# Earlier evacuation of the token-major value tile in the ScalarE head loop of the HGRN2 mixer

A Trainium2 kernel in raw Bass, reviewed for correctness before it was run.

## The reference

~~~python
import math
import jax, jax.numpy as jnp
from jax import lax
import numpy as np
D_MODEL = 1024
BATCH = 1
SEQ = 512
DEPTH = 1
HG_HEADS = 4
HG_KDIM = 128
HG_VDIM = 128
HG_WIDTH = HG_HEADS * HG_VDIM
HG_FDIM = HG_HEADS * HG_KDIM
HG_CHUNK = 64
ATT_HEADS = 4
ATT_HEAD_DIM = 128
ATT_WIDTH = ATT_HEADS * ATT_HEAD_DIM
IDX_HEADS = 8
IDX_DIM = 64
INDEX_TOPK_MAX = 256
QUERY_BLOCK = 128
D_MIX = HG_WIDTH + ATT_WIDTH
ROPE_THETA = 500000.0
ROPE_FRACTION = 4
D_FF = -(-8 * D_MODEL // (3 * 256)) * 256
N_MOD = 6
EPS = 1e-6
IN_SIZES = (HG_FDIM, HG_FDIM, HG_WIDTH, HG_WIDTH,
            ATT_WIDTH, ATT_WIDTH, ATT_WIDTH,
            IDX_HEADS * IDX_DIM, IDX_DIM, IDX_HEADS)
D_IN = sum(IN_SIZES)
kernel_name = "hymba_hgrn2_dsa_block"
def rmsnorm(x, gain):
    xf = x.astype(jnp.float32)
    y = xf * lax.rsqrt(jnp.mean(xf * xf, axis=-1, keepdims=True) + EPS)
    return (y * gain.astype(jnp.float32)).astype(x.dtype)
def layernorm(x, w, b):
    xf = x.astype(jnp.float32)
    mu = jnp.mean(xf, axis=-1, keepdims=True)
    var = jnp.mean(jnp.square(xf - mu), axis=-1, keepdims=True)
    y = (xf - mu) * lax.rsqrt(var + EPS)
    return (y * w.astype(jnp.float32) + b.astype(jnp.float32)).astype(x.dtype)
def partial_rope(x, positions):
    d = x.shape[-1]
    rot = d // ROPE_FRACTION
    half = rot // 2
    inv_freq = ROPE_THETA ** (-jnp.arange(half, dtype=jnp.float32) / half)
    ang = positions.astype(jnp.float32)[..., None] * inv_freq
    cos = jnp.cos(ang)[:, :, None, :]
    sin = jnp.sin(ang)[:, :, None, :]
    xf = x.astype(jnp.float32)
    x1, x2, xp = xf[..., :half], xf[..., half:rot], xf[..., rot:]
    out = jnp.concatenate([x1 * cos - x2 * sin, x2 * cos + x1 * sin, xp], axis=-1)
    return out.astype(x.dtype)
def hgrn2_mixer(q, f_raw, i, g_out, lower_bound, out_norm):
    B, T, _ = q.shape
    nc = T // HG_CHUNK
    dt = q.dtype
    qf = jax.nn.silu(q.astype(jnp.float32)) * HG_KDIM ** -0.5
    f = lower_bound + (1.0 - lower_bound) * jax.nn.sigmoid(f_raw.astype(jnp.float32))
    k = 1.0 - f
    logf = jnp.log(f)
    def chunks(a, d):
        return a.reshape(B, nc, HG_CHUNK, HG_HEADS, d).transpose(1, 0, 3, 2, 4)
    qc, kc = chunks(qf, HG_KDIM), chunks(k, HG_KDIM)
    gc = jnp.cumsum(chunks(logf, HG_KDIM), axis=3)
    vc = chunks(i.astype(jnp.float32), HG_VDIM)
    causal = jnp.tril(jnp.ones((HG_CHUNK, HG_CHUNK), dtype=bool))
    def step(S, inp):
        qb, kb, vb, gb = inp
        o_inter = jnp.einsum('bhtk,bhkv->bhtv', qb * jnp.exp(gb), S)
        diff = gb[:, :, :, None, :] - gb[:, :, None, :, :]
        decay = jnp.exp(jnp.where(causal[None, None, :, :, None], diff, -jnp.inf))
        A = jnp.einsum('bhtk,bhsk,bhtsk->bhts', qb, kb, decay)
        o_intra = jnp.einsum('bhts,bhsv->bhtv', A, vb)
        g_last = gb[:, :, -1]
        S_new = jnp.exp(g_last)[..., None] * S + jnp.einsum(
            'bhsk,bhsv->bhkv', kb * jnp.exp(g_last[:, :, None, :] - gb), vb)
        return S_new, o_inter + o_intra
    S0 = jnp.zeros((B, HG_HEADS, HG_KDIM, HG_VDIM), jnp.float32)
    _, o = lax.scan(step, S0, (qc, kc, vc, gc))
    o = o.transpose(1, 0, 3, 2, 4).reshape(B, T, HG_HEADS, HG_VDIM)
    o = o * lax.rsqrt(jnp.mean(o * o, axis=-1, keepdims=True) + EPS)
    o = o * out_norm.astype(jnp.float32).reshape(HG_HEADS, HG_VDIM)
    o = o.reshape(B, T, HG_WIDTH) * jax.nn.silu(g_out.astype(jnp.float32))
    return o.astype(dt)
def dsa_mixer(q, k, v, q_idx, k_idx, w_idx, positions, k_norm_w, k_norm_b):
    B, T, _ = q.shape
    topk = min(INDEX_TOPK_MAX, T // 4)
    nb = T // QUERY_BLOCK
    q = partial_rope(q.reshape(B, T, ATT_HEADS, ATT_HEAD_DIM), positions)
    k = partial_rope(k.reshape(B, T, ATT_HEADS, ATT_HEAD_DIM), positions)
    v = v.reshape(B, T, ATT_HEADS, ATT_HEAD_DIM)
    q_idx = partial_rope(q_idx.reshape(B, T, IDX_HEADS, IDX_DIM), positions)
    k_idx = layernorm(k_idx, k_norm_w, k_norm_b)
    k_idx = partial_rope(k_idx[:, :, None, :], positions)[:, :, 0, :]
    w_idx = w_idx * (IDX_HEADS ** -0.5 * IDX_DIM ** -0.5)
    key_pos = jnp.arange(T, dtype=jnp.int32)
    gather = jax.vmap(lambda a, ix: a[ix])
    scale = ATT_HEAD_DIM ** -0.5
    def to_blocks(a):
        return a.reshape(B, nb, QUERY_BLOCK, *a.shape[2:]).swapaxes(0, 1)
    def block(args):
        qi, wi, qb, tq = args
        s = jnp.einsum('bqhd,bsd->bqhs', qi, k_idx)
        score = jnp.einsum('bqh,bqhs->bqs', wi, jax.nn.relu(s)).astype(jnp.float32)
        score = jnp.where(key_pos[None, None, :] <= tq[None, :, None], score, -jnp.inf)
        _, idx = lax.top_k(score, topk)
        valid = idx <= tq[None, :, None]
        ks = gather(k, idx)
        vs = gather(v, idx)
        logits = jnp.einsum('bqhd,bqkhd->bhqk', qb, ks).astype(jnp.float32) * scale
        logits = jnp.where(valid[:, None], logits, -jnp.inf)
        p = jax.nn.softmax(logits, axis=-1).astype(vs.dtype)
        return jnp.einsum('bhqk,bqkhd->bqhd', p, vs)
    o = lax.map(block, (to_blocks(q_idx), to_blocks(w_idx), to_blocks(q),
                        key_pos.reshape(nb, QUERY_BLOCK)))
    return o.swapaxes(0, 1).reshape(B, T, ATT_WIDTH)
def setup_inputs(seed: int = 0) -> dict:
    key = jax.random.key(seed)
    ks = jax.random.split(key, 20)
    nrm = lambda k, shape, s: jax.random.normal(k, shape, jnp.float32) * s
    gain = lambda k, shape: 1.0 + 0.02 * jax.random.normal(k, shape, jnp.float32)
    x = nrm(ks[0], (BATCH, SEQ, D_MODEL), 1.0)
    c = nrm(ks[1], (BATCH, D_MODEL), 1.0)
    positions = (jnp.arange(SEQ, dtype=jnp.int32)[None, :]
                 + jax.random.randint(ks[2], (BATCH, 1), 0, 4096, dtype=jnp.int32))
    return {
        "x": x,
        "c": c,
        "positions": positions,
        "w_ada": nrm(ks[3], (DEPTH, D_MODEL, N_MOD * D_MODEL), 0.5 * D_MODEL ** -0.5),
        "b_ada": nrm(ks[4], (DEPTH, N_MOD * D_MODEL), 0.01),
        "norm_pre_mix": gain(ks[5], (DEPTH, D_MODEL)),
        "norm_post_mix": gain(ks[6], (DEPTH, D_MODEL)),
        "norm_pre_ffn": gain(ks[7], (DEPTH, D_MODEL)),
        "norm_post_ffn": gain(ks[8], (DEPTH, D_MODEL)),
        "w_in": nrm(ks[9], (DEPTH, D_MODEL, D_IN), D_MODEL ** -0.5),
        "hgrn_lower_bound": nrm(ks[10], (DEPTH + 1, HG_FDIM), 1.0),
        "hgrn_out_norm": gain(ks[11], (DEPTH, HG_WIDTH)),
        "idx_k_norm_w": gain(ks[12], (DEPTH, IDX_DIM)),
        "idx_k_norm_b": nrm(ks[13], (DEPTH, IDX_DIM), 0.02),
        "w_out": nrm(ks[14], (DEPTH, D_MIX, D_MODEL), D_MIX ** -0.5),
        "w_ffn_in": nrm(ks[15], (DEPTH, D_MODEL, 2 * D_FF), D_MODEL ** -0.5),
        "w_ffn_out": nrm(ks[16], (DEPTH, D_FF, D_MODEL), D_FF ** -0.5),
    }
def reference(x, c, positions, w_ada, b_ada, norm_pre_mix, norm_post_mix, norm_pre_ffn,
              norm_post_ffn, w_in, hgrn_lower_bound, hgrn_out_norm, idx_k_norm_w, idx_k_norm_b,
              w_out, w_ffn_in, w_ffn_out):
    split_points = np.cumsum(IN_SIZES)[:-1].tolist()
    lb_all = jnp.cumsum(jax.nn.softmax(hgrn_lower_bound.astype(jnp.float32), axis=0), axis=0)
    for layer in range(DEPTH):
        mod = jax.nn.silu(c) @ w_ada[layer] + b_ada[layer]
        sh_m, sc_m, gt_m, sh_f, sc_f, gt_f = [m[:, None, :] for m in jnp.split(mod, N_MOD, axis=-1)]
        h = rmsnorm(x, norm_pre_mix[layer]) * (1.0 + sc_m) + sh_m
        proj = h @ w_in[layer]
        (hq, hf, hi, hg, aq, ak, av, iq, ik, iw) = jnp.split(proj, split_points, axis=-1)
        o_hg = hgrn2_mixer(hq, hf, hi, hg, lb_all[layer], hgrn_out_norm[layer])
        o_att = dsa_mixer(aq, ak, av, iq, ik, iw, positions,
                          idx_k_norm_w[layer], idx_k_norm_b[layer])
        y = jnp.concatenate([o_hg, o_att], axis=-1) @ w_out[layer]
        x = x + gt_m * rmsnorm(y, norm_post_mix[layer])
        h = rmsnorm(x, norm_pre_ffn[layer]) * (1.0 + sc_f) + sh_f
        gate, up = jnp.split(h @ w_ffn_in[layer], 2, axis=-1)
        y = (jax.nn.silu(gate) * up) @ w_ffn_out[layer]
        x = x + gt_f * rmsnorm(y, norm_post_ffn[layer])
    return x
_drawn_inputs = setup_inputs
def setup_inputs(seed=0):
    import zlib
    import numpy as np
    out = dict(_drawn_inputs(seed))
    spreads = {}
    factors = {'b_ada': 3.092,
     'norm_pre_mix': 4.832,
     'norm_post_mix': 8.0,
     'norm_pre_ffn': 22.583,
     'norm_post_ffn': 35.699,
     'hgrn_out_norm': 8.0,
     'idx_k_norm_w': 8.0,
     'idx_k_norm_b': 8.0}
    for name, (base, spread) in spreads.items():
        noise = np.random.default_rng([zlib.crc32(name.encode()), seed]).standard_normal(out[name].shape)
        drawn = base * np.exp(spread * noise) if base else spread * noise
        out[name] = __import__('jax').numpy.asarray(drawn.astype(out[name].dtype))
    for name, factor in factors.items():
        out[name] = (out[name] * factor).astype(out[name].dtype)
    return out
~~~

## The kernel before

This version passed the check below.

Parts that the change does not touch are left out, as marked.

~~~python
from contextlib import ExitStack
import numpy as np
import concourse.bass as bass
from concourse import mybir
P = 128
D_MODEL = 1024
SEQ = 512
HG_HEADS = 4
ATT_HEADS = 4
HEAD = 128
IDX_HEADS = 8
IDX_DIM = 64
TOPK = min(256, SEQ // 4)
D_FF = -(-8 * D_MODEL // (3 * 256)) * 256
ROPE_THETA = 500000.0
EPS = 1e-6
KT = D_MODEL // P
TT = SEQ // P
FT = D_FF // P
COL_Q, COL_F, COL_I, COL_G = 0, 512, 1024, 1536
COL_AQ, COL_AK, COL_AV, COL_IQ, COL_IK = 2048, 2560, 3072, 3584, 4096
IK_COLS = IDX_DIM + IDX_HEADS
D_IN = COL_IK + IK_COLS
G_HG, G_ATT, G_OUT, G_FIN = 8, 24, 36, 44
PAIRS, FIRST_PAIR = FT // 2, 2
PLAIN = 2 * FIRST_PAIR
G_WIN = G_FIN + 2 * PLAIN
G_FOUT = G_WIN + 4 * (FT - PLAIN)
QUADS = (FT - 2) // 4
FOUT_OPS = ((1, 0), (1, 1), (1, 2), (5, 0), (1, 3), (5, 1), (1, 4), (5, 2), (6, 0), (5, 3), (6, 1), (5, 4), (6, 2),
            (4, 0), (6, 3), (4, 1), (6, 4), (4, 2), (2, 0), (4, 3), (2, 1), (4, 4), (3, 0), (3, 1), (3, 2), (3, 3),
            (7, 0), (3, 4), (7, 1), (7, 2), (7, 3), (7, 4), (2, 2), (2, 3), (2, 4))
FOUT_AT = {op: n for n, op in enumerate(FOUT_OPS)}
N_OPS = len(FOUT_OPS)
N_GROUPS = G_FOUT + N_OPS + 2
FOUT_BANKS = {1: (6, 7), 2: (6, 7), 5: (4, 5), 7: (4, 5), 6: (0, 1), 3: (0, 1), 4: (2, 3)}
OUT_BANKS = (6, 0, 7, 1, 2, 4, 3, 5)
ACT_PART = {1: 0, 3: 0, 6: 1, 7: 1, 2: 2, 4: 3}
ADD_TO = {1: (0, 1), 5: (1, 1), 6: (1, 0), 3: (0, 1)}
CHAIN = {1: 5, 5: 6, 6: 4, 3: 7}
LOAD_OF = {1: (0, 0), 2: (1, 0), 3: (1, 1)}
RAW_USES = (((1, 0), (5, 0), (6, 0), (4, 0), (3, 2), (7, 2)), ((1, 1), (5, 1), (6, 1), (4, 1), (3, 3), (7, 3)),
# ... lines 43 to 45 left out
RAW_OF = {use: raw for raw, uses in enumerate(RAW_USES) for use in uses}
ADDS = [op for op in FOUT_OPS if op[0] in CHAIN]
ADDED_AS = {(CHAIN[kind], q): n for n, (kind, q) in enumerate(ADDS)}
LOADED_AS = {use: 1 + n for uses in RAW_USES for n, use in enumerate(u for u in uses if u not in ADDED_AS)}
SUMS_AHEAD = {1: 0, 3: 1, 5: 2, 7: 3, 9: 4}
LAST_SUMS_AHEAD = {11: 0, 13: 1, 14: 2, 15: 3, 17: 4}
U_HG, U_ATT, U_OUT, U_FIN, U_FOUT = (2, 2, 2, 2), (6, 6, 6), (10, 10, 10, 6), (12, 12, 12, 8), (23, 23, 23, 19)
ADA_COLS = 512
START_ADA = KT
START_TILES = ((0,), (1,), (2, 3), (4, 5), (6, 7))
START_USED = (1, 2, 4, 6, 8)
SUM_LOADS, SUMS = 12, 24
IDX_COLS = IDX_HEADS * IDX_DIM + IK_COLS
IDX_ORDER = (4, 0, 1, 2, 3)
SCORE_ORDER = [(t, h + 4 * half + 2 * (n > 2)) for half in range(2)
               for n, t in enumerate((1, 2, 3, 1, 2, 3)) for h in range(2)]
SUM_AT = (0, 2, 1, 3)
HALF = SEQ // 2
QUART = KT * P // 2
LEVELS = 10
RUN_STEPS = (0, 7, 16, 23, 29, 31)
LAST_STEPS = (0, 7, 12, 16, 20, 23)
RUN_ROUNDS = ((0,), (1, 2, 3), (4, 5), (6, 7, 8), (9, 10, 11))
FIRST_ROUNDS = ((0, 1), (2, 3, 4), (5, 6, 7), (8, 9, 10), (11, 12, 13))
LAST_ROUNDS = ((0,), (1, 2), (3,), (4, 5, 6), (7, 8))
PARTNER_HEAD = [(r + 16) % 32 for r in range(32)]
PARTNER_IDX = [(r + 8) % 16 if r < 16 else r for r in range(32)]
ROUNDS = TOPK // 8
NEG = -1e30
TAKEN = -3e38
C_BADA, C_PRE_MIX, C_PRE_FFN, C_ONORM, C_LB = 0, 48, 56, 64, 68
N_PRM = 76
def tile_count(i, v, each, more):
    return i * (2 * each) + (each * (v - PLAIN) + more)
def build(nc, x, c, positions, w_ada, b_ada, norm_post_mix, norm_post_ffn, w_in, w_out, w_ffn_in, w_ffn_out, small_rows,
          small_cols, out):
    f32, f32r, u32, i32 = mybir.dt.float32, mybir.dt.float32r, mybir.dt.uint32, mybir.dt.int32
    ALU, ACT = mybir.AluOpType, mybir.ActivationFunctionType
    ds = bass.ds
    ctx = ExitStack()
    with ctx:
        def sb(name, cols, dt=f32, parts=P):
            return ctx.enter_context(nc.sbuf_tensor(name, [parts, cols], dt))
        def sem(name):
            return ctx.enter_context(nc.semaphore(name))
# ... lines 91 to 211 left out
        ps = [ctx.enter_context(nc.psum_tensor(f"ps{b}", [P, SEQ], f32)) for b in range(8)]
# ... lines 213 to 269 left out
        def _(sp):
# ... lines 271 to 421 left out
            def load_fout(use):
                raw = RAW_OF[use]
                if isinstance(use, int):
                    sp.dma_start(out_raw[raw], w_ffn_out[0][use * P:(use + 1) * P, :]).then_inc(raw_loaded[raw], 16)
                else:
# ... lines 427 to 447 left out
        def _(pool):
# ... lines 449 to 489 left out
            def weight_sums(i, v, last_two):
                gate_w, up_w = w_raw[2 * v], w_raw[2 * v + 1]
                if isinstance(i, int) and v == 0:
                    if not last_two:
                        pool.wait_ge(xs_ok, KT)
# ... lines 495 to 519 left out
        @block.scalar
        def _(sc):
            def split_hi(slot, use, free, n=1024):
                sc.wait_ge(w_loaded[slot], use * 16 + 16)
                if free is not None:
                    sc.wait_ge(group_done, free)
                sc.activation(w_hi[slot][:, 0:n], w_raw[slot][:, 0:n], ACT.Copy).then_inc(hi_ok, 1)
            def split_first_hi():
                sc.wait_ge(w_loaded[0], U_FIN[0] * 16 + 16)
                sc.wait_ge(gate_mm, 2)
                sc.activation(first_hi[:, :], w_raw[0][:, :], ACT.Copy).then_inc(hi_ok, 1)
            def split_second_hi():
                sc.wait_ge(w_loaded[1], U_FIN[1] * 16 + 16)
                sc.activation(second_hi[:, :], w_raw[1][:, :], ACT.Copy).then_inc(hi_ok, 1)
            sc.wait_ge(c_mm, 1)
            sc.wait_ge(const_step, 4)
            sc.activation(silu_pad[:, :].rearrange("p (k m) -> p k m", k=KT)[:, :, 0], ps[6][:, 0:KT],
                          ACT.Silu).then_inc(silu_ok, 1)
            def row_stats(seen, t):
                n = TT * seen + t
                if seen:
                    sc.wait_ge(res_ok, 2 * (t + 1))
                else:
                    sc.wait_ge(x_loaded[t], 16)
                if n:
                    sc.wait_ge(ss_ok, n)
                sc.activation(junk_rows if seen else junk_x, xr[:, t * D_MODEL:(t + 1) * D_MODEL], ACT.Square,
                              accum_out=ss[:, t:t + 1]).then_inc(ss_ok, 1)
                sc.wait_ge(ss_ok, n + 1)
                sc.activation(rstd[:, t:t + 1], ss[:, t:t + 1], ACT.Ln, scale=1.0 / D_MODEL,
                              bias=eps[:, :]).then_inc(ln_ok, 1)
                sc.wait_ge(ln_ok, n + 1)
                sc.activation(rstd[:, t:t + 1], rstd[:, t:t + 1], ACT.Exp, scale=-0.5).then_inc(rstd_ok, 1)
            def norm_hi(shift_at, scale_cols):
                def scaled(out, k):
                    return sc.activation(out, ps[k][:, :], ACT.Identity, scale=scale_cols[:, k:k + 1],
                                         bias=mod[:, shift_at + k:shift_at + k + 1])
                for k in range(0, KT, 2):
                    if k == 0:
                        sc.wait_ge(xt_mm, KT + 1)
                        scaled(h_hi[:, 0:SEQ], 0).then_inc(hhi_ok, 1)
                    else:
                        sc.wait_ge(xt_mm, KT + k + 2)
                        scaled(h32[k + 1], k + 1).then_inc(h32_odd, 1)
                        sc.wait_ge(h32_even, k // 2 + 1)
                        sc.activation(h_hi[:, k * SEQ:(k + 1) * SEQ], h32[k], ACT.Copy).then_inc(hhi_ok, 1)
                    sc.wait_ge(h32_odd, k // 2 + 1)
                    sc.activation(h_hi[:, (k + 1) * SEQ:(k + 2) * SEQ], h32[k + 1], ACT.Copy).then_inc(hhi_ok, 1)
            nc.scalar.preload_act_table_set("natural_log_exp_and_others")
            sc.wait_ge(const_step, 2)
            def copy_xt_low(t):
                sc.wait_ge(xt_mm, 2 * t + 1)
                sc.activation(xt.rearrange("p (k s) -> p k s", k=KT)[:, 0:4, t * P:(t + 1) * P],
                              ps[2 * (t % 3)][:, :].rearrange("p (k s) -> p k s", k=4), ACT.Copy).then_inc(xt_low, 1)
            row_stats(0, 0)
            row_stats(0, 1)
            row_stats(0, 2)
            row_stats(0, 3)
            copy_xt_low(0)
            copy_xt_low(1)
            copy_xt_low(2)
            copy_xt_low(3)
            def split_idx(k):
                split_hi(k % 4, k // 4, k - 3 if k >= 4 else None, IDX_COLS)
            def copy_rows(unit):
                n = 2 * P * len(START_TILES[unit])
                sc.wait_ge(ada_used, START_USED[unit])
                if unit:
                    sc.wait_ge(start_cols, unit)
                sc.activation(ada_rows[:, 0:n], ps[7][:, 0:n], ACT.Copy).then_inc(start_rows, 1)
            def split_h(k):
                sc.wait_ge(start_scale, 1 + [k in tiles for tiles in START_TILES].index(True))
                sc.activation(h_hi[:, k * SEQ:(k + 1) * SEQ], xt[:, k * SEQ:(k + 1) * SEQ], ACT.Identity,
                              scale=scale_mix[:, k:k + 1], bias=mod[:, k:k + 1]).then_inc(hhi_ok, 1)
            def sines(kind):
                for n in (2 * kind, 2 * kind + 1):
                    sc.wait_ge(ang_step, (25, 27, 12, 14)[n])
                    sc.activation((cos_h, sin_h, cos_i, sin_i)[n], ang[n], ACT.Sin).then_inc(sin_ok, 1)
            sc.wait_ge(xt_high, TT)
            copy_rows(0)
            split_idx(0)
            split_h(0)
            split_idx(1)
            copy_rows(1)
            split_h(1)
            for unit in (2, 3, 4):
                k = START_TILES[unit][0]
                split_idx(k)
                copy_rows(unit)
                split_h(k)
                split_idx(k + 1)
                split_h(k + 1)
                if unit == 3:
                    sines(1)
            nc.scalar.preload_act_table_set("natural_log_exp_and_others")
            split_hi(0, U_HG[0], G_HG - 3)
            split_hi(1, U_HG[1], G_HG - 2)
            def copy_idx(at):
                n = IDX_ORDER[at]
                rows = IK_COLS if n == 4 else P
                if n == IDX_ORDER[-1]:
                    sc.wait_ge(group_done, G_HG)
                else:
                    sc.wait_ge(idx_done, at + 1)
                sc.activation(ikw[0:rows, :] if n == 4 else iq[:, n * SEQ:(n + 1) * SEQ], ps[n][0:rows, :],
                              ACT.Copy).then_inc(idx_raw, 1)
            copy_idx(0)
            copy_idx(1)
            copy_idx(2)
            sc.wait_ge(ik_mm, 1)
            sc.activation(relu[0], ps[7][:, :], ACT.Square).then_inc(ik_act, 1)
            copy_idx(3)
            copy_idx(4)
            sc.wait_ge(wt_mm, 1)
            sc.activation(w_tok[:, :], ps[4][:, 0:IDX_HEADS * TT], ACT.Copy,
                          scale=float(IDX_HEADS ** -0.5 * IDX_DIM ** -0.5)).then_inc(wt_ok, 1)
            sc.wait_ge(ik_mm, 2)
            sc.activation(relu[1], ps[6][:, :], ACT.Ln, scale=1.0 / IDX_DIM, bias=eps[:, :]).then_inc(ik_act, 1)
            sc.wait_ge(ik_act, 2)
            sc.activation(relu[1], relu[1], ACT.Exp, scale=-0.5).then_inc(ik_act, 1)
            split_hi(2, U_HG[2], G_HG - 1)
            split_hi(3, U_HG[3], G_HG)
            def hg_f(hh):
                sc.wait_ge(group_done, hh * 4 + (G_HG + 1))
                if not (isinstance(hh, int) and hh == 0):
                    sc.wait_ge(lvl_mm, hh * LEVELS + (2 - LEVELS))
                sc.activation(f_, ps[1][:, :], ACT.Sigmoid).then_inc(f_sig, 1)
            def hg_q(hh):
                sc.wait_ge(group_done, hh * 4 + (G_HG + 2))
                sc.activation(q_silu, ps[0][:, :], ACT.Silu).then_inc(q_ok, 1)
            def hg_i(hh):
                sc.wait_ge(group_done, hh * 4 + (G_HG + 3))
                sc.activation(i_t, ps[1][:, :], ACT.Copy).then_inc(i_raw, 1)
                split_hi(0, hh + (U_HG[0] + 1), hh * 4 + (G_HG + 1))
            def hg_g(hh):
                sc.wait_ge(group_done, hh * 4 + (G_HG + 4))
                sc.activation(mix[:, ds(hh * SEQ, SEQ)], ps[0][:, :], ACT.Silu).then_inc(g_ok, 1)
            def hg_next_hi(hh):
                split_hi(1, hh + (U_HG[1] + 1), hh * 4 + (G_HG + 2))
            def level_32(h):
                sc.wait_ge(lvl_mm, h * LEVELS + 7)
                pv = ps[2][:, 0:P].rearrange("p (c t) -> p c t", c=TT)
                sc.activation(at_diag[0:32, :, 32:64], pv[0:32, :, :], ACT.Copy)
                sc.activation(at_diag[64:96, :, 96:128], pv[64:96, :, :], ACT.Copy).then_inc(outer_out, 1)
                sc.wait_ge(lvl_out, h * 6 + 6)
                bv = blk.rearrange("p (c t) -> p c t", c=TT)
                for j in range(4):
                    rows = slice(32 * j, 32 * j + 32)
                    last_copy = sc.activation(at_diag[rows, :, rows], bv[rows, :, :], ACT.Copy)
                last_copy.then_inc(blk_out, 1)
            def level_64(h):
                sc.wait_ge(lvl_mm, h * LEVELS + 8)
                pv = ps[3][:, 0:2 * P].rearrange("p (c t) -> p c t", c=TT)
                sc.activation(at_diag[0:64, :, 64:128], pv[0:64, :, :], ACT.Copy).then_inc(outer_out, 1)
            def outer_levels(h):
                sc.wait_ge(lvl_mm, h * LEVELS + 9)
                sc.activation(att_hg[:, P:2 * P], ps[2][:, 0:P], ACT.Copy)
                sc.activation(att_hg[:, 2 * SEQ + 3 * P:3 * SEQ], ps[2][:, P:2 * P], ACT.Copy).then_inc(outer_out, 1)
                sc.wait_ge(lvl_mm, h * LEVELS + 10)
                sc.activation(att_hg[:, 0:2 * SEQ].rearrange("p (c t) -> p c t", c=2)[:, :, 2 * P:4 * P],
                              ps[3][:, :].rearrange("p (c t) -> p c t", c=2), ACT.Copy).then_inc(outer_out, 1)
            def att_raw(h, js=(0, 1, 2)):
                for j, dst in ((j, (aq, ak, av)[j]) for j in js):
                    sc.wait_ge(group_done, h * 3 + (G_ATT + j + 1))
                    sc.activation(dst, ps[(1, 0, 1)[j]][:, :], ACT.Copy).then_inc(a_raw, 1)
                    if j == 0:
                        split_hi(2, h + U_ATT[2], h * 3 + G_ATT)
                    else:
                        split_hi(j - 1, h + (U_ATT[j - 1] + 1), h * 3 + (G_ATT + j))
            def keep(h, st):
                sc.wait_ge(lvl_ready, h * LEVELS + (st + 1))
                for at, (now, ahead) in enumerate(zip(level_tiles(st), level_tiles(st + 1))):
                    last_copy = sc.activation(level_halves(ahead, 1 << (st - 1))[:, :, at, :],
                                              level_halves(now, 1 << (st - 1))[:, :, at, :], ACT.Copy)
                last_copy.then_inc(lvl_kept, 1)
            def hg_body(h, last):
                sc.wait_ge(iv_mm, h + 1)
                sc.activation(i_tok, ps[6][:, :], ACT.Copy).then_inc(iv_ok, 1)
                keep(h, 2)
                if not last:
                    nc.scalar.preload_act_table_set("sigmoid_and_others")
                if last:
                    keep(h, 4)
                    att_raw(0, (0,))
                    keep(h, 6)
                    att_raw(0, (1,))
                    level_32(h)
                else:
                    split_hi(2, h + 1 + U_HG[2], h * 4 + (G_HG + 3))
                    keep(h, 4)
                    hg_f(h + 1)
                    hg_q(h + 1)
                    keep(h, 6)
                    split_hi(3, h + 1 + U_HG[3], h * 4 + (G_HG + 4))
                    level_32(h)
                    hg_i(h + 1)
                level_64(h)
                outer_levels(h)
                sc.wait_ge(o_mm, h + 1)
                sc.activation(o_sq, ps[7][:, :], ACT.Square).then_inc(osq_ok, 1)
                if last:
                    att_raw(0, (2,))
                else:
                    sc.wait_ge(osq_ok, h * 2 + 1)
                    sc.activation(o_hi, o_sq, ACT.Copy).then_inc(osq_ok, 1)
                    hg_g(h + 1)
                nc.scalar.preload_act_table_set("natural_log_exp_and_others")
                if not last:
                    hg_next_hi(h + 1)
                sc.wait_ge(oss_mm, h + 1)
                sc.activation(o_rstd, ps[4][:, :], ACT.Ln, scale=1.0 / HEAD, bias=eps[:, :]).then_inc(oln_ok, 1)
                sc.wait_ge(oln_ok, h + 1)
                sc.activation(o_rstd, o_rstd, ACT.Exp, scale=-0.5).then_inc(ors_ok, 1)
            sc.activation(hg_par[:, :].rearrange("p (h n) -> p h n", n=3)[:, :, 1], lb_diff[:, :],
                          ACT.Sigmoid).then_inc(lb_ok, 1)
            def relu_four(first):
                for at in range(first, first + 4):
                    n = first + SUM_AT[at % 4]
                    t = SCORE_ORDER[n][0]
                    sc.wait_ge(sc_mm, n + 1)
                    if first:
                        sc.wait_ge(sc_acc, at - 3)
                    sc.activation(relu[n % 4][:, 0:P * (t + 1)], ps[2 + n % 4][:, 0:P * (t + 1)],
                                  ACT.Relu).then_inc(sc_relu, 1)
            hg_f(0)
            relu_four(0)
            sines(0)
            relu_four(4)
            hg_q(0)
            sc.wait_ge(small, 1)
            sc.wait_ge(f_sig, 1)
            sc.activation(f_w, f_, ACT.Identity, scale=hg_par[:, 0:1], bias=hg_par[:, 1:2]).then_inc(f_ok, 1)
            for first in range(8, 24, 4):
                relu_four(first)
                if first == 8:
                    sc.wait_ge(f_ok, 1)
                    sc.activation(k_b, f_w, ACT.Copy, scale=float(-HEAD ** -0.5),
                                  bias=float(HEAD ** -0.5)).then_inc(lvl_ready, 1)
            hg_i(0)
            sc.activation(ones_r[:, :], ones[:, :], ACT.Copy).then_inc(gate_hi_ok, 1)
            hg_g(0)
            hg_next_hi(0)
            sc.wait_ge(gate_zero, 2)
            with sc.Fori(0, HG_HEADS - 1) as h:
                hg_body(h, False)
            hg_body(HG_HEADS - 1, True)
            def split_x_hi(k):
                tile_k = slice(k * SEQ, (k + 1) * SEQ)
                sc.activation(h_hi[:, tile_k], mix[:, tile_k], ACT.Copy).then_inc(xs_hi, 1)
            def att_body(h, last):
                if last:
                    for k in range(4):
                        split_x_hi(k)
                        if k in (1, 2):
                            split_hi(1 + k, U_OUT[1 + k], G_OUT)
                sc.wait_ge(v_mm, h + 1)
                sc.activation(av_tok, ps[6][:, :], ACT.Copy).then_inc(v_ok, 1)
                def put_pt(t):
                    sc.wait_ge(pt_mm, h * 4 + (t + 1))
                    sc.activation(pt.rearrange("p (s t) -> p s t", s=TT)[:, 0:t + 1, t * P:(t + 1) * P],
                                  ps[7 - t % 2 if last else 4 + t % 2][:, 0:P * (t + 1)].rearrange(
                                      "p (s t) -> p s t", s=t + 1),
                                  ACT.Copy).then_inc(pt_ok, 1)
                for t in range(TT):
                    sc.wait_ge(nm_ok, h * 4 + (t + 1))
                    sc.activation(probs[t], probs[t], ACT.Exp, bias=nmx[:, t:t + 1], scale=float(HEAD ** -0.5),
                                  accum_out=rs[:, t:t + 1]).then_inc(exp_ok, 1)
                    if t == 1 and not last:
                        att_raw(h + 1, (0,))
                    if t >= 2:
                        put_pt(t - 2)
                    if last and t == 2:
                        sc.wait_ge(sum_used, KT)
                        sc.activation(first_hi[:, :], sum_gate_mix, ACT.Copy).then_inc(gate_hi_ok, 1)
                if not last:
                    att_raw(h + 1, (1,))
                put_pt(2)
                put_pt(3)
                if not last:
                    att_raw(h + 1, (2,))
            att_body(0, False)
            with sc.Fori(1, ATT_HEADS - 1) as h:
                att_body(h, False)
            sc.wait_ge(hg_out, HG_HEADS)
            att_body(ATT_HEADS - 1, True)
            for k in range(4, KT):
                if k == KT - 1:
                    sc.wait_ge(att_out, ATT_HEADS)
                split_x_hi(k)
            def y_square(seen, b):
                n = 8 * seen + b
                if b >= 2:
                    sc.wait_ge(ysq_ok, n - 1)
                sc.activation(junk[:, (b % 2) * SEQ:(b % 2 + 1) * SEQ], ps[OUT_BANKS[b] if seen else b][:, :], ACT.Square,
                              accum_out=ss[:, 8 + b:9 + b]).then_inc(ysq_ok, 1)
                sc.wait_ge(ysq_ok, n + 1)
            def y_first(seen, t):
                sc.wait_ge(half_done, TT * seen + t + 1)
                y_square(seen, 2 * t)
                sc.activation(ss[:, 4 + t:5 + t], ss[:, 8 + 2 * t:9 + 2 * t], ACT.Identity, scale=1.0 / D_MODEL,
                              bias=eps[:, :]).then_inc(yb_ok, 1)
            def y_second(seen, t):
                n = TT * seen + t
                if t < TT - 1:
                    sc.wait_ge(tile_done, (TT - 1) * seen + t + 1)
                else:
                    sc.wait_ge(group_done, (G_FIN, N_GROUPS)[seen])
                y_square(seen, 2 * t + 1)
                sc.wait_ge(yb_ok, n + 1)
                sc.activation(rstd[:, 4 + t:5 + t], ss[:, 9 + 2 * t:10 + 2 * t], ACT.Ln, scale=1.0 / D_MODEL,
                              bias=ss[:, 4 + t:5 + t]).then_inc(yln_ok, 1)
                sc.wait_ge(yln_ok, n + 1)
                sc.activation(rstd[:, 4 + t:5 + t], rstd[:, 4 + t:5 + t], ACT.Exp, scale=-0.5).then_inc(yrs_ok, 1)
            for k in range(4, KT):
                split_hi(k % 4, U_OUT[k % 4] + 1, G_OUT + k - 3)
            for t in range(TT):
                y_first(0, t)
                if t:
                    row_stats(1, t - 1)
                y_second(0, t)
                if t == 1:
                    split_first_hi()
                elif t == 2:
                    split_second_hi()
            def last_stats():
                t, n = TT - 1, 2 * TT - 1
                sc.wait_ge(res_ok, 2 * TT - 1)
                sc.wait_ge(ss_ok, n)
                sc.activation(junk_rows[:, 0:SEQ], xr[:, 2 * t * SEQ:(2 * t + 1) * SEQ], ACT.Square,
                              accum_out=ss[:, t:t + 1]).then_inc(ss_ok, 1)
                sc.wait_ge(ss_ok, n + 1)
                sc.wait_ge(ss_half, 1)
                sc.activation(rstd[:, t:t + 1], ss[:, t:t + 1], ACT.Ln, scale=1.0 / D_MODEL,
                              bias=ss_last[:, :]).then_inc(ln_ok, 1)
                sc.wait_ge(ln_ok, n + 1)
                sc.activation(rstd[:, t:t + 1], rstd[:, t:t + 1], ACT.Exp, scale=-0.5).then_inc(rstd_ok, 1)
            sc.wait_ge(sum_rows, 1)
            sc.activation(ada_rows[:, :], ps[3][:, :], ACT.Copy).then_inc(sum_cols, 1)
            last_stats()
            sc.wait_ge(scale_ok, 1)
            norm_hi(24, scale_ffn)
            def plain_silu(i, v):
                sc.wait_ge(group_done, G_FIN + 4 * i + 2 * v + 1)
                sc.activation(part(act, (2 * i + v) * SEQ), ps[2 * v][:, :], ACT.Silu).then_inc(silu_done[v], 1)
            def feature_sum_hi(n):
                sc.wait_ge(ht_32_ok, n + 1)
                if n == 3:
                    sc.wait_ge(group_done, G_WIN)
                    out, src = (t.rearrange("p (k s) -> p k s", k=4) for t in (h_hi[:, 0:4 * SEQ], ht_32[3]))
                    out = out[:, :, HALF:SEQ]
                else:
                    out, src = part(ht_hi, ht_place[n], 4 * HALF), ht_32[n]
                sc.activation(out, src, ACT.Copy).then_inc(ht_hi_ok, 1)
            def win_hi(i, v, u):
                sc.wait_ge(group_done, tile_count(i, v, 4, G_WIN - 3 + u))
                if u == 0:
                    sc.wait_ge(w_loaded[2 * v], i * 16 + (U_FIN[2 * v] * 16 + 16))
                elif u == 3:
                    sc.wait_ge(w_loaded[2 * v + 1], i * 16 + (U_FIN[2 * v + 1] * 16 + 16))
                else:
                    sc.wait_ge(s_ok, tile_count(i, v, 4, 0 + 2 * u))
                src = win_source(v, u)
                sc.activation(w_hi[u][:, 0:src.shape[1]], src, ACT.Copy).then_inc(hi_ok, 1)
            def win_tile(i, v, next_hi):
                bank = 4 - 4 * v
                first = isinstance(i, int) and i == FIRST_PAIR and v == 0
                def snap(out, b):
                    sc.activation(out, ps[bank + b][:, 0:HALF], ACT.Copy).then_inc(snap_ok, 1)
                sc.wait_ge(snap_mm, tile_count(i, v, 3, 1))
                if not first:
                    sc.wait_ge(gate_sum, tile_count(i, v, 2, -1))
                snap(p1, 0)
                next_hi(0)
                sc.wait_ge(snap_mm, tile_count(i, v, 3, 2))
                if not first:
                    sc.wait_ge(gate_sum, tile_count(i, v, 2, 0))
                snap(pu, 0)
                sc.wait_ge(group_done, tile_count(i, v, 4, G_WIN + 2))
                if not first:
                    sc.wait_ge(up_sum, tile_count(i, v, 2, -1))
                snap(p5, 2)
                next_hi(1)
                sc.wait_ge(snap_mm, tile_count(i, v, 3, 3))
                if not first:
                    sc.wait_ge(up_sum, tile_count(i, v, 2, 0))
# ... lines 905 to 980 left out
        def _(ve):
            V = nc.vector
# ... lines 983 to 1223 left out
            def head_tail(h):
# ... lines 1225 to 1227 left out
                ve.wait_ge(on_ok, h + 1)
                ve.wait_ge(hp_ok, h * 2 + (2 if isinstance(h, int) and h == HG_HEADS - 1 else 3))
                ve.wait_ge(g_ok, h + 1)
                V.scalar_tensor_tensor(out=mix[:, ds(h * SEQ, SEQ)], in0=o_n, scalar=hp_out[:, :],
                                       in1=mix[:, ds(h * SEQ, SEQ)], op0=ALU.mult, op1=ALU.mult).then_inc(hg_out, 1)
                ve.wait_ge(hg_out, h + 1)
            def prepare(h, first=False):
# ... lines 1235 to 1246 left out
                V.tensor_tensor(q_f, q_silu, f_w, ALU.mult).then_inc(lvl_ready, 1)
            def hg_body(h):
                ahead = 0 if isinstance(h, int) and h == 0 else 2
                run_rounds = RUN_ROUNDS
                if isinstance(h, int):
                    run_rounds = {0: FIRST_ROUNDS, HG_HEADS - 1: LAST_ROUNDS}[h]
                def find_eight(n):
                    t = (n + ahead) % 3 + 1
                    if not (isinstance(h, int) and h == 0 and n < 3):
                        wait_apart(top_rep, h * 12 + (n + ahead - 2))
                    V.max(top8[:, 8 * (t - 1):8 * t], sc_t[t]).then_inc(top_max, 1)
                def take_eight(n):
                    t = (n + ahead) % 3 + 1
                    wait_apart(top_max, h * 12 + (n + ahead + 1))
                    V.match_replace(out=sc_t[t], in_to_replace=top8[:, 8 * (t - 1):8 * t], in_values=sc_t[t],
                                    imm_value=TAKEN).then_inc(top_rep, 1)
                if isinstance(h, int) and h == 0:
                    prepare(0, True)
                    split_lo(G_HG + 4, 0)
# ... lines 1266 to 1289 left out
                def take_block(st):
# ... lines 1291 to 1293 left out
                    if st == 0:
                        if not (isinstance(h, int) and h == 0):
                            ve.wait_ge(blk_out, h)
                        V.tensor_tensor(bv, pv, m.to_broadcast([P, TT, 32]), ALU.mult).then_inc(lvl_out, 1)
# ... lines 1298 to 1300 left out
                def next_low(run):
                    if isinstance(h, int) and h == HG_HEADS - 1:
                        if run in (0, 2, 4):
                            split_lo(*{0: (G_ATT + 1, 1), 2: (G_ATT + 2, 2), 4: (G_ATT + 3, 0)}[run])
                    elif run < 4:
                        split_lo(h * 4 + (G_HG + 5 + run), (run + 1) % 4)
                for run, rounds in enumerate(run_rounds):
                    if run == 0:
# ... lines 1309 to 1317 left out
                        take_block(1)
                        if not (isinstance(h, int) and h == 0):
                            head_tail(h - 1)
                        next_low(0)
                        continue
                    if run < 4:
                        ve.wait_ge(lvl_mm, h * LEVELS + (2 * run + 2))
                        advance(2 * run + 1)
                        advance(2 * run + 2)
                    elif not (isinstance(h, int) and h == HG_HEADS - 1):
                        ve.wait_ge(lvl_mm, h * LEVELS + LEVELS)
                        prepare(h + 1)
                    low_first = run == 2 and isinstance(h, int) and h == HG_HEADS - 1
                    if low_first:
                        take_block(2 * run)
# ... lines 1333 to 1341 left out
                    for n in rounds:
                        take_eight(n)
                    if run == 4 and isinstance(h, int) and h == HG_HEADS - 1:
                        ve.wait_ge(lvl_mm, h * LEVELS + LEVELS)
                    if run > 1 and not low_first:
                        next_low(run)
                if isinstance(h, int) and h == HG_HEADS - 1:
                    ve.wait_ge(sin_ok, 4)
                    att_rotate(0)
                    find_eight(9)
                    take_eight(9)
            def att_rotate(h):
                rot = slice(0, 32)
                for n, dst in enumerate((aq, ak)):
# ... lines 1356 to 1363 left out
                    V.tensor_tensor(dst[rot, :], f_w[rot, :], tot[rot, :], ALU.add).then_inc(a_rope, 1)
            hg_body(0)
            with ve.Fori(1, HG_HEADS - 1) as h:
                hg_body(h)
            hg_body(HG_HEADS - 1)
            def att_body(h, first, last):
                sums = ((0, 1, 2), range(3, 8), range(8, 13), (13, 14))[h]
# ... lines 1371 to 1655 left out
        def _(te):
# ... lines 1657 to 1817 left out
            for unit in (2, 3, 4):
                k, first = START_TILES[unit][0] - 1, 4 * int(unit == 2)
                idx_high(k, IDX_ORDER[:first])
                start_ada(unit)
# ... lines 1822 to 1829 left out
            def hg_project(hh, start, end):
                for j, k in ((s // KT, s % KT) for s in range(start, end)):
                    if k == 0:
                        te.wait_ge(lo_ok, hh * 4 + (G_HG + j + 1))
                        if j >= 2:
                            te.wait_ge((f_sig, q_ok)[j - 2], hh + 1)
                        elif isinstance(hh, int) and hh == 0:
                            te.wait_ge(idx_raw, 3 - j)
                        else:
                            te.wait_ge((i_raw, g_ok)[j], hh)
                    feature_step(k, j, 1 - j % 2)
            def att_project(h, start, end):
                for j, k in ((s // KT, s % KT) for s in range(start, end)):
                    if k == 0:
                        te.wait_ge(lo_ok, h * 3 + (G_ATT + j + 1))
                        if isinstance(h, int) and h == 0:
                            te.wait_ge((i_raw, g_ok, a_raw)[j], (HG_HEADS, HG_HEADS, 1)[j])
                        elif j != 1:
# ... lines 1848 to 1890 left out
            te.wait_ge(sc_relu, 24)
            def hg_body(h, last_head):
                def level(st):
                    te.wait_ge(lvl_ready, h * LEVELS + (st + 1))
# ... lines 1895 to 1932 left out
                def project(run):
                    start, end = (LAST_STEPS if last_head else RUN_STEPS)[run:run + 2]
                    if run == 0 and not (isinstance(h, int) and h == 0):
                        steps(start, start + 2)
                        te.wait_ge(o_split, h + 32)
# ... lines 1938 to 1964 left out
                else:
                    hg_project(h + 1, 31, 32)
            hg_body(0, False)
            with te.Fori(1, HG_HEADS - 1) as h:
                hg_body(h, False)
            hg_body(HG_HEADS - 1, True)
            def logits(h, t, bank):
                if t >= 2:
# ... lines 1973 to 2229 left out
_INS = ["x", "c", "positions", "w_ada", "b_ada", "norm_pre_mix", "norm_post_mix", "norm_pre_ffn", "norm_post_ffn",
# ... lines 2231 to 2242 left out
def kernel(**inputs):
# ... lines 2244 to 2254 left out
    for name, a in given.items():
        arrays[f"in_{name}"] = a
        args.append(nc.dram_tensor(f"in_{name}", a.shape, mybir.dt.from_np(a.dtype), kind="ExternalInput").ap())
    out = nc.dram_tensor("out_0", (1, SEQ, D_MODEL), mybir.dt.float32, kind="ExternalOutput").ap()
# ... lines 2259 to 2262 left out
~~~

## The change

The change takes the copy of the transposed values from `ps[6]` into `i_tok` out of the start of each HGRN2 head on ScalarE and places it near the end of the previous head. There it fills the time ScalarE would otherwise spend waiting for `oss_mm`. The copy becomes a helper, `keep_i`, with a separate call for head 0, which has no predecessor. The sigmoid table preload also moves to the top of the body so that it overlaps the first wait.

~~~diff
--- before.py
+++ after.py
@@ -691,14 +691,17 @@
                 for at, (now, ahead) in enumerate(zip(level_tiles(st), level_tiles(st + 1))):
                     last_copy = sc.activation(level_halves(ahead, 1 << (st - 1))[:, :, at, :],
                                               level_halves(now, 1 << (st - 1))[:, :, at, :], ACT.Copy)
                 last_copy.then_inc(lvl_kept, 1)
-            def hg_body(h, last):
+            def keep_i(h):
                 sc.wait_ge(iv_mm, h + 1)
                 sc.activation(i_tok, ps[6][:, :], ACT.Copy).then_inc(iv_ok, 1)
-                keep(h, 2)
+            def hg_body(h, last):
                 if not last:
                     nc.scalar.preload_act_table_set("sigmoid_and_others")
+                if isinstance(h, int) and h == 0:
+                    keep_i(0)
+                keep(h, 2)
                 if last:
                     keep(h, 4)
                     att_raw(0, (0,))
                     keep(h, 6)
@@ -725,8 +728,9 @@
                     hg_g(h + 1)
                 nc.scalar.preload_act_table_set("natural_log_exp_and_others")
                 if not last:
                     hg_next_hi(h + 1)
+                    keep_i(h + 1)
                 sc.wait_ge(oss_mm, h + 1)
                 sc.activation(o_rstd, ps[4][:, :], ACT.Ln, scale=1.0 / HEAD, bias=eps[:, :]).then_inc(oln_ok, 1)
                 sc.wait_ge(oln_ok, h + 1)
                 sc.activation(o_rstd, o_rstd, ACT.Exp, scale=-0.5).then_inc(ors_ok, 1)
~~~

## The check

The check is the build for the chip, then a run in the instruction-level simulator with its race detector on. The run must end, and the outputs must be finite and agree with the reference within bounds. The ways it can end:

A. it passes
B. a data race: two accesses to the same memory (SBUF, PSUM or DRAM) that nothing orders, a PSUM bank conflict among them
C. a semaphore race: a wait that different increments can meet, or an increment or clear that is not ordered with a wait and can change what the wait sees
D. deadlock or hang: instructions wait on each other for ever, whether the build finds the cycle, the simulator stops, or the run times out
E. NaN or inf turns up in an output or on the way
F. wrong values: finite, but they differ from the reference by more than the check allows
G. a read of memory that was never written or still holds another tile's data, or an access out of bounds
H. the build refuses the kernel: no space, an operand or instruction that the hardware rules do not allow, or a check of the builder such as low-precision accumulation
I. the chip stops the program with an error

## The review, before the run

**Least trusted place: who issues the copy for head 0.** Before the change every body began with `sc.wait_ge(iv_mm, h + 1)`, the copy `ps[6]` → `i_tok`, and `.then_inc(iv_ok, 1)`. The copy ran once for each head 0, 1, 2 and 3. It now has two call sites:

- `if isinstance(h, int) and h == 0: keep_i(0)`
- `if not last: ... keep_i(h + 1)`

ScalarE's driver code is unchanged: `with sc.Fori(0, HG_HEADS - 1) as h: hg_body(h, False)`, then `hg_body(HG_HEADS - 1, True)`. The loop body is traced once, with `h` a runtime loop value. `isinstance(h, int)` is therefore false while it is traced, and no instruction is emitted for `keep_i(0)`. The only other call passes the Python integer 3, which fails `h == 0`.

VectorE and TensorE peel head 0: `hg_body(0)` and `hg_body(0, False)` stand before `Fori(1, HG_HEADS - 1)`. The same test works there. ScalarE has no such peel for this mixer; its `att_body(0, False)` peel belongs to a different body.

**Counts.**

- Loop trips 0, 1 and 2 issue `keep_i(1)`, `keep_i(2)` and `keep_i(3)`, which wait for `iv_mm` ≥ 2, 3 and 4.
- `iv_ok` receives three increments in all instead of four. The first comes only at the end of trip 0.
- The consumer of `iv_ok` is in omitted lines. `i_tok` is the token-major value operand of the output matmul, so TensorE must wait for `iv_ok` ≥ h + 1 before it, which is 1 for head 0.

**The cycle.** In trip 0 ScalarE passes the level copies and the next head's projections as far as it can. It then reaches `sc.wait_ge(o_mm, h + 1)`, needing 1, before it can reach `keep_i(1)`. TensorE raises `o_mm` only after the head-0 output matmul, which waits for `iv_ok` ≥ 1. The first `iv_ok` increment lies behind that `o_mm` wait on ScalarE, and it also needs `iv_mm` ≥ 2 from head 1. Neither engine can move, and VectorE stops behind them. If the TensorE wait stands earlier, the cycle only closes sooner.

**Alternatives to a hang.** If no wait on `iv_ok` guarded the matmul, TensorE would read an `i_tok` never written for head 0, giving wrong values. A dedicated semaphore with one increment per head makes that unlikely.

**Checked and judged sound apart from this:**

- Overwriting `i_tok` for head h + 1 while head h still uses it: ScalarE has already passed `sc.wait_ge(o_mm, h + 1)` in the same body.
- `keep_i(h + 1)` before `sc.wait_ge(oss_mm, h + 1)`: what ScalarE produces for the sum-of-squares matmul, `o_sq` and `o_hi`, comes before it. The head h + 1 transposes depend on `i_t` from `hg_i(h + 1)`, earlier in the body. Neither needs `o_rstd` first, as far as the shown code tells.
- Last head: its copy is issued in trip 2 with `h + 1 == 3`, so the body for head 3 rightly omits it.
- Table sets: `keep` and `keep_i` use `ACT.Copy`. The Trainium skill's page "ScalarE: Activation LUTs" says copy is a filler function present in every set, so moving the preload does not change values. `Ln` and `Exp` still follow the natural-log preload.
- Losing the head-0 `iv_mm` wait does not obviously expose `i_t`: `hg_i(1)` still waits on a later `group_done` from TensorE.
- Shapes, dtypes, banks and allocations are unchanged, so the build has nothing new to refuse.

A correct version would call `keep_i(0)` as straight-line code before the `Fori`, or peel trip 0.

Chances: A 3%, B 2%, C 1%, D 90%, E 1%, F 1%, G 2%, H 0%, I 0%.

Forecast: D.

## The result

The version deadlocked.

~~~text
DeadlockException: Deadlock detected!
simulate(): machine quiescent with 8 timeline(s) still parked — deadlock:
  core 0 I-159: parked on SemWait { wait: SyncWait { sync_type: semaphore, id: 149, ant_name: Some("lo_ok"), wait_mode: sem_ge_reg, wait_value: None, wait_reg: Some("SP_tmp_156") }, receive_overhead_ns: 0 }
  core 0 I-2350: parked on SemWait { wait: SyncWait { sync_type: semaphore, id: 199, ant_name: Some("osq_ok"), wait_mode: sem_ge_reg, wait_value: None, wait_reg: Some("DVE_tmp_2347") }, receive_overhead_ns: 7 }
  core 0 I-4496: parked on SemWait { wait: SyncWait { sync_type: semaphore, id: 189, ant_name: Some("iv_ok"), wait_mode: sem_ge_imm, wait_value: Some(1), wait_reg: None }, receive_overhead_ns: 12 }
  core 0 I-511: parked on SemWait { wait: SyncWait { sync_type: semaphore, id: 220, ant_name: Some("att_out"), wait_mode: sem_ge_imm, wait_value: Some(4), wait_reg: None }, receive_overhead_ns: 35 }
  core 0 I-513: parked on DeviceAcquire { device: Engine { engine: Pool, component: WAIT_STAGE }, role: OTHER, parts: DeviceParts { mask: 65535, mode: 0 } }
  core 0 I-7074: parked on DeviceAcquire { device: Engine { engine: Activation, component: WAIT_STAGE }, role: OTHER, parts: DeviceParts { mask: 65535, mode: 0 } }
  core 0 I-7090: parked on DeviceAcquire { device: Engine { engine: DVE, component: WAIT_STAGE }, role: OTHER, parts: DeviceParts { mask: 65535, mode: 0 } }
  core 0 I-957: parked on SemWait { wait: SyncWait { sync_type: semaphore, id: 198, ant_name: Some("o_mm"), wait_mode: sem_ge_reg, wait_value: None, wait_reg: Some("Activation_tmp_891") }, receive_overhead_ns: 8 }
  Core 0: ACT waits for PE, PE waits for ACT.
  The program has branches, so an instruction said to be still to come may never run.
  Core 0: ACT is stuck at I-957 (Activation, kernel.py:722): o_mm (Sem198) is 0 and must be >= 1. PE I-4501 (Matmult, kernel.py:1962) would add 1, but comes 5 instructions after I-4496, where PE is stuck; 2 more instructions would add to it.
  Core 0: PE is stuck at I-4496 (EventSemaphore, just before kernel.py:1962): iv_ok (Sem189) is 0 and must be >= 1. ACT I-981 (Activation, kernel.py:697) would add 1, but comes 10 instructions after I-957, where ACT is stuck.
  Core 0: PL is stuck at I-511 (Memset, kernel.py:489): att_out (Sem220) is 0 and must be >= 4. DVE I-2845 (TensorCopy, kernel.py:1426) would add 1, but comes 289 instructions after I-2350, where DVE is stuck; 3 more instructions would add to it.
[cut]
~~~

## The repair

A later version passed the same check. Against the failing version:

~~~diff
--- before.py
+++ after.py
@@ -692,20 +692,18 @@
                     last_copy = sc.activation(level_halves(ahead, 1 << (st - 1))[:, :, at, :],
                                               level_halves(now, 1 << (st - 1))[:, :, at, :], ACT.Copy)
                 last_copy.then_inc(lvl_kept, 1)
             def keep_i(h):
                 sc.wait_ge(iv_mm, h + 1)
                 sc.activation(i_tok, ps[6][:, :], ACT.Copy).then_inc(iv_ok, 1)
             def hg_body(h, last):
                 if not last:
                     nc.scalar.preload_act_table_set("sigmoid_and_others")
-                if isinstance(h, int) and h == 0:
-                    keep_i(0)
                 keep(h, 2)
                 if last:
                     keep(h, 4)
                     att_raw(0, (0,))
                     keep(h, 6)
                     att_raw(0, (1,))
                     level_32(h)
                 else:
                     split_hi(2, h + 1 + U_HG[2], h * 4 + (G_HG + 3))
@@ -758,18 +756,19 @@
                 if first == 8:
                     sc.wait_ge(f_ok, 1)
                     sc.activation(k_b, f_w, ACT.Copy, scale=float(-HEAD ** -0.5),
                                   bias=float(HEAD ** -0.5)).then_inc(lvl_ready, 1)
             hg_i(0)
             sc.activation(ones_r[:, :], ones[:, :], ACT.Copy).then_inc(gate_hi_ok, 1)
             hg_g(0)
             hg_next_hi(0)
             sc.wait_ge(gate_zero, 2)
+            keep_i(0)
             with sc.Fori(0, HG_HEADS - 1) as h:
                 hg_body(h, False)
             hg_body(HG_HEADS - 1, True)
             def split_x_hi(k):
                 tile_k = slice(k * SEQ, (k + 1) * SEQ)
                 sc.activation(h_hi[:, tile_k], mix[:, tile_k], ACT.Copy).then_inc(xs_hi, 1)
             def att_body(h, last):
                 if last:
                     for k in range(4):
~~~

## Which parts matter

Each of these was run through the same check:

- only the part of the repair at lines 701 to 702 (from `if isinstance(h, int) and h == 0:`) of the failing version: deadlocked, as before
- only the part of the repair at lines 767 to 767 (from `with sc.Fori(0, HG_HEADS - 1) as h:`) of the failing version: passed the check

## Why

The change turned the copy of `ps[6]` into `i_tok` into a helper, `keep_i`, and split its single call site in two. Heads 1, 2 and 3 are served by `keep_i(h + 1)` near the end of the previous head's body. Head 0 was meant to be served by:

- `if isinstance(h, int) and h == 0:`
- `keep_i(0)`

On ScalarE that branch is never true. The body is traced twice. Under `with sc.Fori(0, HG_HEADS - 1) as h:` the name `h` is a loop value and not a Python integer. In `hg_body(HG_HEADS - 1, True)` it is the integer 3. No instruction is emitted for `keep_i(0)`.

VectorE and TensorE do peel head 0, with `hg_body(0)` and `hg_body(0, False)` before `Fori(1, HG_HEADS - 1)`. The same test is meaningful there. ScalarE starts its loop at 0.

**Counts.** Before the change, `iv_ok` was raised once per head, four times in all. Afterwards three raises remain, in trips 0, 1 and 2 of the loop. The first comes late in trip 0.

**Order on ScalarE.** The trip-0 body reaches the Square of `ps[7]` behind `sc.wait_ge(o_mm, h + 1)`. This is I-957 at line 722. Its threshold sits in a register, and the tool reports it as 1, so `h` is 0. The copy in `keep_i` is line 697, I-981. The tool places it 10 instructions after I-957.

**Order on TensorE.** PE stands at I-4496, a wait for `iv_ok` ≥ 1 with an immediate value, just before line 1962. The Matmult at line 1962 that would raise `o_mm`, I-4501, comes 5 instructions later.

So TensorE waits for `iv_ok`, whose first increment lies behind ScalarE's wait on `o_mm`. ScalarE waits for `o_mm`, whose first increment lies behind TensorE's wait on `iv_ok`. Both semaphores are short of 1, and neither engine can move. The tool's summary is "ACT waits for PE, PE waits for ACT".

The other engines stopped in consequence. VectorE is parked on `osq_ok`, which the stuck Square itself would raise. The tool puts the `att_out` increment that GPSIMD needs behind the point where VectorE is stuck. SP's wait on `lo_ok` is printed, but its explanation is cut.

**The repair.** It adds `keep_i(0)` as straight-line code after `sc.wait_ge(gate_zero, 2)` and before the `Fori`. Head 0's copy is then issued once, and `iv_ok` gets its first increment before ScalarE can reach the `o_mm` wait. The total is four again. Its wait, `iv_mm` ≥ 1, stands where the version before the change had it, at the entry to head 0. This restores the missing producer, so it is a cure and not a way to quiet the check.

The runs of parts decide which lines matter. The added call alone passed. Deleting the `isinstance` lines alone deadlocked as before, which fits a branch that emitted nothing. That deletion is tidying. The passing runs keep the moved table preload and the `keep_i(h + 1)` call, so neither is at fault.

**Not settled.** In trip 0, `keep_i(1)` also waits for `iv_mm` ≥ 2. Whether TensorE could have raised that while stuck in head 0 cannot be told from the printed lines. The deadlock does not depend on it. No timings are printed, so whether the earlier copy saves time is open too.

## On a chip

Yes. The code as built never issues head 0's copy, so TensorE's wait on `iv_ok` and ScalarE's wait on `o_mm` would hold each other on the chip too. This rests on the code and on the Trainium skill's page "Debugging Trainium Hangs", which names unsatisfiable semaphore waits as a cause of hangs that end in a timeout; no chip run is shown.

## The review in hindsight

The review was right in both the letter and the cause. The deciding step was to ask which call site serves head 0 and then look at the driver: "The loop body is traced once, with `h` a runtime loop value. `isinstance(h, int)` is therefore false while it is traced". Comparing ScalarE's `Fori(0, HG_HEADS - 1)` with the peeled loops of VectorE and TensorE explained why the idiom works on two engines and not on the third.

The count of three `iv_ok` increments and the cycle through `sc.wait_ge(o_mm, h + 1)` match the tool's two stuck engines. The consumer of `iv_ok` was in omitted lines. The review inferred its place before the output matmul, and the message confirmed it at I-4496.

The proposed straight-line `keep_i(0)` before the `Fori` is the line that passed alone. The alternative of peeling trip 0 was not run. No real flaw shows in the reasoning that led to the deadlock.

## What to carry to other kernels

When work is moved from the start of a loop body to the end of the previous trip, write out who issues it for the first trip, and count the increments over all trips against the waits. A Python test such as `isinstance(h, int) and h == 0` emits code only where the body is traced with the Python integer 0, so check the loop's driver on that very engine even if the idiom works on the others. In the version that passed here, the head-0 call stands as straight-line code before the `Fori`.
